# A change to a kernel

A Trainium2 kernel in raw Bass. Each change is traced through the code before it is run; then its result is given, and at the end why.

## The inputs

From the reference program:

~~~python
D_MODEL = 1024
BATCH = 1
SEQ = 512
DEPTH = 1
DEC_BATCH = 8
DEC_SEQ = 4
PAST_LEN = 512
PAGE_SIZE = 128
ATTN_W = D_MODEL // 2
POOL_W = D_MODEL - ATTN_W
HEAD_DIM = 64
QK_HEAD = 2 * HEAD_DIM
VAL_DIM = 2 * HEAD_DIM
N_HEADS = ATTN_W // VAL_DIM
QK_W = N_HEADS * QK_HEAD
POOL_WINDOWS = (2, 4, 8, 16)
N_POOL_GROUPS = len(POOL_WINDOWS)
POOL_GROUP_W = POOL_W // N_POOL_GROUPS
POOL_BUF = max(POOL_WINDOWS) - 1
IN_W = POOL_W + 2 * QK_W + N_HEADS * VAL_DIM
MIX_W = POOL_W + N_HEADS * VAL_DIM
N_EXPERTS = 32
TOP_K = 4
D_FF = D_MODEL
SWIGLU_LIMIT = 7.0
SWIGLU_ALPHA = 1.702
EXPERT_BLOCK = 128
Q_BLOCK = 128
RMS_EPS = 1e-6
NEG_INF = -1e30
kernel_name = 'hymba_pool_diffattn_moe_step'
_drawn_inputs = setup_inputs
def setup_inputs(seed: int = 0) -> dict:
    key = jax.random.key(seed)
    ks = jax.random.split(key, 26)
    f32 = jnp.float32
    n_pages = PAST_LEN // PAGE_SIZE
    n_used = DEC_BATCH * n_pages
    n_phys = n_used + max(1, n_used // 4)
    def nrm(k, shape, s):
        return jax.random.normal(k, shape, f32) * s
    page_table = jax.random.permutation(ks[5], n_phys)[:n_used].reshape(DEC_BATCH, n_pages).astype(jnp.int32)
    return {
        'x_prompt': nrm(ks[0], (BATCH, SEQ, D_MODEL), 1.0),
        'x_sample': nrm(ks[1], (DEC_BATCH, DEC_SEQ, D_MODEL), 1.0),
        'state_pool': nrm(ks[2], (DEPTH, DEC_BATCH, POOL_BUF, POOL_W), 1.0),
        'cache_k': nrm(ks[3], (DEPTH, n_phys, PAGE_SIZE, N_HEADS, QK_HEAD), 1.0),
        'cache_v': nrm(ks[4], (DEPTH, n_phys, PAGE_SIZE, N_HEADS, VAL_DIM), 1.0),
        'page_table': page_table,
        'norm1_g': 1.0 + nrm(ks[6], (DEPTH, D_MODEL), 0.02),
        'w_in': nrm(ks[7], (DEPTH, D_MODEL, IN_W), D_MODEL ** -0.5),
        'pool_w': nrm(ks[8], (DEPTH, N_POOL_GROUPS, POOL_GROUP_W, POOL_GROUP_W), POOL_GROUP_W ** -0.5),
        'pool_scale': 1.0 + nrm(ks[9], (DEPTH, POOL_W), 0.1),
        'lambda_q1': nrm(ks[10], (DEPTH, HEAD_DIM), 0.1),
        'lambda_k1': nrm(ks[11], (DEPTH, HEAD_DIM), 0.1),
        'lambda_q2': nrm(ks[12], (DEPTH, HEAD_DIM), 0.1),
        'lambda_k2': nrm(ks[13], (DEPTH, HEAD_DIM), 0.1),
        'subln_g': 1.0 + nrm(ks[14], (DEPTH, VAL_DIM), 0.02),
        'w_out': nrm(ks[15], (DEPTH, MIX_W, D_MODEL), MIX_W ** -0.5),
        'norm2_g': 1.0 + nrm(ks[16], (DEPTH, D_MODEL), 0.02),
        'router_w': nrm(ks[17], (DEPTH, D_MODEL, N_EXPERTS), D_MODEL ** -0.5),
        'router_b': nrm(ks[18], (DEPTH, N_EXPERTS), 0.01),
        'w1': nrm(ks[19], (DEPTH, N_EXPERTS, D_MODEL, 2 * D_FF), D_MODEL ** -0.5),
        'b1': nrm(ks[20], (DEPTH, N_EXPERTS, 2 * D_FF), 0.01),
        'w2': nrm(ks[21], (DEPTH, N_EXPERTS, D_FF, D_MODEL), D_FF ** -0.5),
        'b2': nrm(ks[22], (DEPTH, N_EXPERTS, D_MODEL), 0.01),
        'normf_g': 1.0 + nrm(ks[23], (D_MODEL,), 0.02),
    }
def setup_inputs(seed=0):
    import zlib
    import numpy as np
    out = dict(_drawn_inputs(seed))
    spreads = {}
    factors = {'lambda_q1': 3.948, 'b1': 8.0, 'b2': 8.0, 'normf_g': 2.903}
    for name, (base, spread) in spreads.items():
        noise = np.random.default_rng([zlib.crc32(name.encode()), seed]).standard_normal(out[name].shape)
        drawn = base * np.exp(spread * noise) if base else spread * noise
        out[name] = jnp.asarray(drawn.astype(out[name].dtype))
    for name, factor in factors.items():
        out[name] = (out[name] * factor).astype(out[name].dtype)
    return out
~~~

## The kernel

This version passes the check below. Parts that the changes do not touch are left out, as marked.

~~~python
import math
from contextlib import ExitStack
import numpy as np
import concourse.bass as bass
from concourse import mybir
ALU = mybir.AluOpType
ACT = mybir.ActivationFunctionType
F32 = mybir.dt.float32
F32R = mybir.dt.float32r
I32 = mybir.dt.int32
U32 = mybir.dt.uint32
AX = mybir.AxisListType.X
P = 128
D = 1024
SEQ = 512
NB = 8
NS = 4
NTOK = SEQ + NB * NS
TILES = [(0, 128), (128, 128), (256, 128), (384, 128), (512, 32)]
NT = len(TILES)
H = 4
HD = 64
PAST = 512
PAGES = 4
POOLW = 512
BUF = 15
NE = 32
TOPK = 4
KT = D // P
EPS = 1e-6
LAMBDA_INIT = 0.2
LIMIT = 7.0
GATED_TOP = 7.0 / (1.0 + math.exp(-1.702 * 7.0))
WINDOWS = (2, 4, 8, 16)
SLOPES = [2.0 ** (-8.0 * (h + 1) / H) for h in range(H)]
MASKED = 1e34
RAW, RAW_OWN, RING = 6, 4, 4
CH = 2048
W1C, W2C = 8, 4
PER = W1C + W2C
PRO = 12
TABLE = NE + 3
SPARE = NE + 2
UNUSED = 65536.0
A_V, A_QT, A_KT, A_DIST = 0, 2560, 4736, 6912
A_KN, A_BAND, A_US = 8000, 10560, 12352
A_XN, A_SQ1 = 8000, 9024
A_P, A_A, A_AT, A_ON, A_SQ = 8000, 10048, 11072, 12096, 12608
A_S, A_PT = 10240, 11328
A_H, A_XG, A_OH = 0, 5120, 6144
A_ACT, A_L, A_RAW = 7168, 8192, 9216
A_G2, A_H2T, A_SQ2, A_RW = 8192, 6144, 9216, 5120
A_RT, A_TRI, A_CUM = 5376, 5888, 10240
A_LAM, A_GSUB = 12864, 13120
ARENA = 13312
FINAL = (4, 0, 1, 2, 3)
SLOT_H = (0, 1, 3, 4, 2)
C_ID, C_IOTA = 0, 128
C_TOK = C_IOTA + 640
C_NEGM, C_M0, C_M1, C_SLOPE = C_TOK + 5, C_TOK + 6, C_TOK + 7, C_TOK + 8
C_EYE = C_TOK + 9
C_EPS = C_EYE + NE
NCONST = C_EPS + 1
# ... lines 64 to 110 left out
UNITS = units()
LAST_UNIT = [max(i for i, u in enumerate(UNITS) if u[0] == c) + 1 for c in range(8)]
def build(nc, a):
# ... lines 114 to 117 left out
    h2_dram = nc.dram_tensor("h2_rows", [NTOK, D], F32).ap()
    y_dram = nc.dram_tensor("expert_rows", [NTOK * TOPK, D], F32).ap()
    with ExitStack() as ctx:
        def sb(name, shape, dt=F32):
            return ctx.enter_context(nc.sbuf_tensor(name, shape, dt))
        def sem(name):
            return ctx.enter_context(nc.semaphore(name))
# ... lines 125 to 129 left out
        ar = sb("arena", [P, ARENA])
# ... lines 131 to 134 left out
        st = sb("stats", [P, 64])
# ... lines 136 to 150 left out
        ps = ctx.enter_context(nc.psum_tensor("ps", [P, 8, 512], F32))
        def A(at, *shape):
            n = int(np.prod(shape))
            v = ar[:, at:at + n]
            if len(shape) == 2:
                v = v.rearrange("p (a b) -> p a b", a=shape[0])
            if len(shape) == 3:
                v = v.rearrange("p (a b c) -> p a b c", a=shape[0], b=shape[1])
            return v
        ident = cst[:, C_ID:C_ID + P]
# ... lines 161 to 163 left out
        before = A(A_CUM, NT + 1, NE)
        tri, ones = A(A_TRI, P), A(A_TRI + P, P)
        iota = cst[:, C_IOTA:C_IOTA + 640]
        v_nat, q_t, k_t = A(A_V, NT, 512), A(A_QT, H, NTOK), A(A_KT, H, NTOK)
# ... lines 168 to 176 left out
        page = raw[:, 0:3, :].rearrange("p s (a n) -> p (s a) n", a=4)
        kt_s, q_blk = raw[:, 3, 0:1024].rearrange("p (a n) -> p a n", a=2), raw[:, 3, 1024:2048].rearrange("p (a n) -> p a n", a=32)
        pr = A(A_P, 4, 512)
        aa, at_sb = A(A_A, 2, 512), A(A_AT, 2, 512)
        o_nat, o_sq = A(A_ON, 512), A(A_SQ, 512)
        s_smp, p_t = A(A_S, 2, 544), A(A_PT, 2, 5, 64)
        p_cols = A(A_PT, 2 * 5 * 64 + 32)
        h_res, xg = A(A_H, NT, D), A(A_XG, D)
        onehot = t_hi[:, 0:NT, 3 * P:4 * P]
        vals_c = t_hi[:, NT, 3 * P:3 * P + 2 * NT].rearrange("p (t b) -> p t b", b=2)
# ... lines 187 to 195 left out
        choices += [y[:, i:i + 2, :].rearrange("p s n -> p (s n)").bitcast(F32) for y, i in ((hi, 0), (hi, 2), (lo, 0))]
        def y_fin(t):
            return raw[:, t // 2, D * (t % 2):D * (t % 2) + D]
        def sample_cols(y, t):
            return y[:, 4:8, 512 + 16 * t:528 + 16 * t].rearrange("p h (b q) -> p h b q", q=NS)
        def every_32(src):
            return src.rearrange("p h (b x) -> p h b x", x=32)[:, :, :, 0:NS]
# ... lines 203 to 214 left out
        s_dve, s_act_c, s_pool_c = sem("dve_chain"), sem("act_chain"), sem("pool_chain")
# ... lines 216 to 218 left out
        s_d, s_de, s_po, s_ph, s_pl = sem("pool_diff"), sem("pool_diff_out"), sem("pool_lin"), sem("pool_hi"), sem("pool_lo")
        s_sc, s_sb, s_mx, s_e = sem("scores_done"), sem("scores_biased"), sem("max_done"), sem("exp_done")
        s_a, s_atr, s_ate, s_pv = sem("weights_done"), sem("weights_transposed"), sem("weights_t_out"), sem("pv_done")
        s_oc = sem("o_copied")
        s_os, s_or, s_on, s_ot, s_oh_, s_ol = (sem(n) for n in ("o_squares", "o_root", "o_normed", "o_transposed", "o_hi", "o_lo"))
        s_pg = [sem(f"pages_loaded{i}") for i in range(3)]
        s_qb, s_kp, s_kc, s_sss = sem("q_blocks"), sem("pages_used"), sem("page_t_out"), sem("sample_scores")
        s_smx, s_se, s_sa, s_ptr, s_pe = (sem(n) for n in ("sample_max", "sample_exp", "sample_weights", "sample_wt", "sample_wt_out"))
        s_xr, s_w, s_he = [sem(f"x_reloaded{i}") for i in range(3)], sem("w_out_unit"), sem("h_unit")
        s_n2, s_r2, s_h2, s_h2d, s_h2t, s_h2e, s_lg, s_lge = (sem(n) for n in ("n2_squares", "n2_root", "h2_done", "h2_stored", "h2_transposed", "h2t_out", "router_done", "logits_out"))
        s_gm, s_ge, s_sel, s_rk, s_tab = sem("gate_max"), sem("gate_exp"), sem("selected"), sem("ranks"), sem("tables_done")
# ... lines 230 to 247 left out
        def first(m):
            return PRO + W1C + PER * (m - 1)
        def second(m):
            return PRO + W1C + PER * m + W1C
        EXTRA = PRO + PER * NE
# ... lines 253 to 402 left out
        def _(pool):
# ... lines 404 to 431 left out
            def reload_x(t, signal):
                src, r = x_in[t]
                n = TILES[t][1]
                pool.dma_start(h_res[0:n, SLOT_H[t], :], src[r:r + n, :]).then_inc(signal, 16)
            reload_x(0, s_xr[0])
            reload_x(1, s_xr[0])
            pool.wait_ge(s_qb, 2)
            pool.wait_ge(s_sss, NB * H)
            reload_x(2, s_xr[1])
            reload_x(3, s_xr[1])
            pool.dma_start(g2, a["norm2_g"].to_broadcast([P, D])).then_inc(s_late2, 16)
            pool.dma_start(rbias, a["router_b"].to_broadcast([P, NE])).then_inc(s_late2, 16)
# ... lines 444 to 523 left out
        def _(act_e):
            def gate_exp(t):
                n = TILES[t][1]
                act_e.wait_ge(s_gm, t + 1)
                act_e.activation(gate[0:n, t, :], top[0:n, 0:4], ACT.Exp, bias=st[0:n, 44:45], accum_out=st[0:n, 45:46]).then_inc(s_ge, 1)
# ... lines 529 to 598 left out
            def o_root(i, n):
                act_e.wait_ge(s_os, i + 1)
                act_e.activation(st[0:n, 28:32], st[0:n, 28:32], ACT.Sqrt, scale=1.0 / P, bias=eps[0:n]).then_inc(s_or, 1)
            def o_hi(i):
                act_e.wait_ge(s_ot, i + 1)
                src = ps[:, 7, :].rearrange("p (h c) -> p h c", c=P)
                if i < 4:
                    act_e.activation(t_hi[:, 4:8, P * i:P * i + P], src, ACT.Copy).then_inc(s_oh_, 1)
                else:
                    act_e.activation(sample_cols(t_hi, i - 4), every_32(src), ACT.Copy).then_inc(s_oh_, 1)
            def weights_t(i):
                nk = P * (i // 4 + 1)
                act_e.wait_ge(s_atr, i + 1)
                if i >= 2:
                    act_e.wait_ge(s_pv, i - 1)
                act_e.activation(at_sb[:, i % 2, 0:nk], ps[:, 4 + i % 2, 0:nk], ACT.Copy).then_inc(s_ate, 1)
            for i in range(17):
                if i < 16:
                    nk = P * (i // 4 + 1)
                    act_e.wait_ge(s_mx, i + 1)
                    for c in range(2):
                        w = pr[:, 2 * (i % 2) + c, 0:nk]
                        e = act_e.activation(w, w, ACT.Exp, bias=st[:, 20 + 2 * (i % 2) + c:21 + 2 * (i % 2) + c],
                                             accum_out=st[:, 24 + 2 * (i % 2) + c:25 + 2 * (i % 2) + c])
                    e.then_inc(s_e, 1)
                if i >= 1:
                    weights_t(i - 1)
                    if i >= 6 and i % 4 == 2:
                        o_root(i // 4 - 1, P)
                    if i >= 8 and i % 4 == 0:
                        o_hi(i // 4 - 2)
            o_root(3, P)
            act_e.wait_ge(s_ust, 32)
            def sample_exp(t):
                act_e.wait_ge(s_smx, t + 1)
                act_e.activation(s_smp[:, t, :], s_smp[:, t, :], ACT.Exp, bias=st[:, 32 + t:33 + t], accum_out=st[:, 34 + t:35 + t]).then_inc(s_se, 1)
            for m in range(NB * H):
                act_e.wait_ge(s_kp, m + 1)
                if m >= 2:
                    act_e.wait_ge(s_sss, m - 1)
                act_e.activation(kt_s[:, m % 2, :], ps[:, m % 3, :], ACT.Copy).then_inc(s_kc, 1)
                if m == 5:
                    o_hi(3)
                if m == 20:
                    sample_exp(0)
            sample_exp(1)
            start = Chunks(PRO, 0)
            def norm2_sums(t):
                n = TILES[t][1]
                act_e.wait_ge(s_he, 4 * t + 4)
                act_e.activation(sq2[0:n, :], h_res[0:n, SLOT_H[t], :], ACT.Square, accum_out=st[0:n, 36 + t:37 + t]).then_inc(s_n2, 1)
                act_e.wait_ge(s_n2, t + 1)
                act_e.activation(st[0:n, 36 + t:37 + t], st[0:n, 36 + t:37 + t], ACT.Sqrt, scale=1.0 / D, bias=eps[0:n]).then_inc(s_r2, 1)
            def h2_out(t):
                n = TILES[t][1]
                act_e.wait_ge(s_h2t, t + 1)
                if t >= 2:
                    act_e.wait_ge(s_lg, t - 1)
                src = ps[:, 0:2, :].rearrange("p b (k c) -> p (b k) c", c=P)[:, :, 0:n]
                act_e.activation(h2_t[:, t % 2, :].rearrange("p (k c) -> p k c", c=P)[:, :, 0:n], src, ACT.Copy).then_inc(s_h2e, 1)
            o_root(4, P)
            norm2_sums(0)
            norm2_sums(1)
            o_hi(4)
            norm2_sums(2)
            h2_out(0)
            o_root(5, P)
            norm2_sums(3)
            o_hi(5)
            h2_out(1)
            gate_exp(0)
            h2_out(2)
            gate_exp(1)
            act_e.activation(st[:, 60:61], eps, ACT.Sqrt)
            norm2_sums(4)
            act_e.activation(st[:, 61:62], eps, ACT.Exp)
            h2_out(3)
            h2_out(4)
            gate_exp(2)
            gate_exp(3)
            gate_exp(4)
            def expert_hi(ck, j):
                act_e.wait_ge(s_pc, ck.number(j) - PRO - RING + 1)
                split_hi(ck.raw_slot(j), ck.slot(j), ck.loaded(j))
# ... lines 683 to 777 left out
        def _(v):
            chain = [0]
            def link(ins):
                chain[0] += 1
                ins.then_inc(s_dve, 1)
                v.wait_ge(s_dve, chain[0])
# ... lines 784 to 840 left out
            def o_squares(i):
                if i > 0:
                    v.wait_ge(s_ot, i)
                v.tensor_copy(o_nat, ps[:, 6, :]).then_inc(s_oc, 1)
                v.wait_ge(s_oc, i + 1)
                link(v.tensor_tensor(o_sq, o_nat, o_nat, ALU.mult))
                v.tensor_reduce(st[:, 28:32], o_sq.rearrange("p (h c) -> p h c", c=P), AX, ALU.add).then_inc(s_os, 1)
            def o_norm(i):
                ov = o_nat.rearrange("p (h c) -> p h c", c=P)
                v.wait_ge(s_or, i + 1)
                link(v.reciprocal(st[:, 28:32], st[:, 28:32]))
                link(v.tensor_tensor(ov, ov, st[:, 28:32].unsqueeze(2).to_broadcast([P, 4, P]), ALU.mult))
                v.tensor_tensor(ov, ov, gsub.unsqueeze(1).to_broadcast([P, 4, P]), ALU.mult).then_inc(s_on, 1)
            def o_lo(i):
                v.wait_ge(s_oh_, i + 1)
                src = ps[:, 7, :].rearrange("p (h c) -> p h c", c=P)
                if i < 4:
                    v.tensor_tensor(t_lo[:, 4:8, P * i:P * i + P], src, t_hi[:, 4:8, P * i:P * i + P].bitcast(F32), ALU.subtract).then_inc(s_ol, 1)
                else:
                    v.tensor_tensor(sample_cols(t_lo, i - 4), every_32(src), sample_cols(t_hi, i - 4).bitcast(F32), ALU.subtract).then_inc(s_ol, 1)
            def bias_max(i):
                qt, h = i // 4, i % 4
                nk = P * (qt + 1)
                v.wait_ge(s_sc, i + 1)
                p2 = 2 * (i % 2)
                for c in range(2):
                    e = v.scalar_tensor_tensor(out=pr[:, p2 + c, 0:nk], in0=dist[:, 384 - P * qt:384 - P * qt + nk], scalar=-SLOPES[h],
                                               in1=ps[:, p2 + c, 0:nk], op0=ALU.mult, op1=ALU.add)
                e.then_inc(s_sb, 1)
                v.wait_ge(s_sb, i + 1)
                v.tensor_reduce(st[:, 20 + p2:22 + p2], pr[:, p2:p2 + 2, 0:nk], AX, ALU.max, negate=True).then_inc(s_mx, 1)
            def weights(i):
# ... lines 873 to 883 left out
            def sample_queries():
                v.wait_ge(s_qb, 1)
                for h in range(H):
                    for c in range(2):
                        rows = slice(HD * c, HD * c + HD)
                        dst = q_blk.rearrange("p (b h) n -> p b h n", h=H)[rows, :, h, 8 * h + 4 * c:8 * h + 4 * c + 4]
                        last = v.tensor_copy(dst, q_t[rows, h, 512:544].rearrange("p (b q) -> p b q", q=NS))
                last.then_inc(s_qb, 1)
            v.wait_ge(s_outp, 16 * 5)
            v.wait_ge(s_ust, 32)
            bias_max(0)
            for i in range(16):
                if i + 1 < 16:
                    bias_max(i + 1)
                weights(i)
                if i == 2:
                    sample_queries()
                if i % 4 == 1 and i >= 5:
                    v.wait_ge(s_pv, i - 1)
                    o_squares(i // 4 - 1)
                if i % 4 == 2 and i >= 6:
                    o_norm(i // 4 - 1)
                if i % 4 == 0 and i >= 8:
                    o_lo(i // 4 - 2)
            o_lo(2)
            v.wait_ge(s_pv, 16)
            o_squares(3)
            o_norm(3)
            o_lo(3)
            def sample_softmax(t):
                v.wait_ge(s_sss, 16 * (t + 1))
                v.scalar_tensor_tensor(out=s_smp[:, t, 0:512], in0=dist_s[:, 0:512], scalar=cst[:, C_SLOPE:C_SLOPE + 1],
                                       in1=ps[:, 4 + t, :], op0=ALU.mult, op1=ALU.add)
                link(v.scalar_tensor_tensor(out=s_smp[:, t, 512:544], in0=dist_s[:, 512 + 32 * t:544 + 32 * t], scalar=cst[:, C_SLOPE:C_SLOPE + 1],
                                            in1=ps[:, 3 + 3 * t, 0:32], op0=ALU.mult, op1=ALU.add))
                v.tensor_reduce(st[:, 32 + t:33 + t], s_smp[:, t, :], AX, ALU.max, negate=True).then_inc(s_smx, 1)
                v.wait_ge(s_se, t + 1)
                link(v.reciprocal(st[:, 34 + t:35 + t], st[:, 34 + t:35 + t]))
                link(v.tensor_tensor(st[:, 34 + t:35 + t], st[:, 34 + t:35 + t], st[:, 18:19], ALU.mult))
                v.tensor_scalar(s_smp[:, t, :], s_smp[:, t, :], st[:, 34 + t:35 + t], None, ALU.mult).then_inc(s_sa, 1)
            def sample_weights(t):
                v.wait_ge(s_ptr, t + 1)
                v.wait_ge(s_pcz, 1)
                w = ps[:, 0 + t, :].rearrange("p (k x c q) -> p k x c q", k=4, c=2, q=NS)
                for k in range(4):
                    e = v.tensor_copy(p_t[:, t, k, :].rearrange("p (x q) -> p x q", q=NS), w[:, k, :, 0, :])
                wn = ps[0:32, 2 + 3 * t, 0:P].rearrange("p (x c q) -> p x c q", c=2, q=NS)
                pn = p_t[0:32, t, 4, :].rearrange("p (x q) -> p x q", q=NS)
                link(v.tensor_copy(pn, wn[:, :, 0, :]))
                for k in range(4):
                    v.tensor_tensor(p_t[:, t, k, :].rearrange("p (x q) -> p x q", q=NS), p_t[:, t, k, :].rearrange("p (x q) -> p x q", q=NS), w[:, k, :, 1, :], ALU.add)
                v.tensor_tensor(pn, pn, wn[:, :, 1, :], ALU.add).then_inc(s_pe, 1)
            def residual(t, chunks=range(4)):
                n = TILES[t][1]
                v.wait_ge(s_xr[t // 2], 16 if t == 4 else 32)
                for c in chunks:
                    i = 4 * t + c
                    v.wait_ge(s_w, i + 1)
                    dst = h_res[0:n, SLOT_H[t], 256 * c:256 * c + 256]
                    v.tensor_tensor(dst, ps[0:n, 3 + i % 2, 0:256], dst, ALU.add).then_inc(s_he, 1)
            def norm2(t):
                n = TILES[t][1]
                v.wait_ge(s_r2, t + 1)
                link(v.reciprocal(st[0:n, 36 + t:37 + t], st[0:n, 36 + t:37 + t]))
                if t >= 2:
                    v.wait_ge(s_h2t, t - 1)
                    v.wait_ge(s_h2d, 16 * (t - 1))
                v.scalar_tensor_tensor(out=h2[0:n, t % 2, :], in0=h_res[0:n, SLOT_H[t], :], scalar=st[0:n, 36 + t:37 + t], in1=g2[0:n, :],
                                       op0=ALU.mult, op1=ALU.mult).then_inc(s_h2, 1)
# ... lines 953 to 974 left out
                v.tensor_scalar(gate[0:n, t, :], gate[0:n, t, :], st[0:n, 46:47], None, ALU.mult).then_inc(s_sel, 1)
            sample_softmax(0)
            sample_softmax(1)
            sample_weights(0)
            residual(0)
            v.wait_ge(s_kp, NB * H + 4 * H)
            o_squares(4)
            o_norm(4)
            sample_weights(1)
            residual(1)
            start = Chunks(PRO, 0)
            v.wait_ge(s_late2, 64)
            v.memset(before[:, 0, :], 0.0)
            link(v.memset(sel, 0.0))
            norm2(0)
            o_lo(4)
            residual(2)
            norm2(1)
            v.wait_ge(s_kp, 2 * NB * H)
            o_squares(5)
            o_norm(5)
            residual(3)
            o_lo(5)
            norm2(2)
            choose(0)
            residual(4, (0, 1))
            norm2(3)
            choose(1)
            residual(4, (2, 3))
            norm2(4)
            choose(2)
            choose(3)
            choose(4)
            v.wait_ge(s_rk, 1)
# ... lines 1009 to 1129 left out
        def _(pe):
# ... lines 1131 to 1206 left out
            def scores(i):
                qt, h = i // 4, i % 4
                nk = P * (qt + 1)
                if i >= 2:
                    pe.wait_ge(s_sb, i - 1)
                for c in range(2):
                    rows = slice(HD * c, HD * c + HD)
                    last = pe.matmul(ps[:, 2 * (i % 2) + c, 0:nk], q_t[rows, h, P * qt:P * qt + P], k_t[rows, h, 0:nk], start=True, stop=True)
                last.then_inc(s_sc, 1)
            def o_transposes(i, n):
                pe.wait_ge(s_on, i + 1)
                if i:
                    pe.wait_ge(s_ol, i)
                for h in range(H):
                    last = pe.transpose(ps[:, 7, P * h:P * h + n], o_nat[0:n, P * h:P * h + P], ident[0:n, 0:n])
                last.then_inc(s_ot, 1)
            pe.wait_ge(s_pl, 4)
            scores(0)
            scores(1)
            for i in range(17):
                if i < 16:
                    if i + 2 < 16:
                        scores(i + 2)
                    pe.wait_ge(s_a, i + 1)
                    if i >= 2:
                        pe.wait_ge(s_ate, i - 1)
                    for k in range(i // 4 + 1):
                        last = pe.transpose(ps[:, 4 + i % 2, P * k:P * k + P], aa[:, i % 2, P * k:P * k + P], ident)
                    last.then_inc(s_atr, 1)
                if i >= 1:
                    qt, h = (i - 1) // 4, (i - 1) % 4
                    if h == 0 and qt:
                        pe.wait_ge(s_oc, qt)
                    if h == 2 and qt:
                        o_transposes(qt - 1, P)
                    pe.wait_ge(s_ate, i)
                    for k in range(qt + 1):
                        last = pe.matmul(ps[:, 6, P * h:P * h + P], at_sb[:, (i - 1) % 2, P * k:P * k + P], v_nat[:, k, P * h:P * h + P], start=k == 0, stop=k == qt)
                    last.then_inc(s_pv, 1)
            def page_transposes(m):
                b, h = m // H, m % H
                if h == 0:
                    pe.wait_ge(s_pg[b % 3], 64 * (b // 3 + 1))
                if m >= 3:
                    pe.wait_ge(s_kc, m - 2)
                for k in range(PAGES):
                    last = pe.transpose(ps[:, m % 3, P * k:P * k + P], page[:, PAGES * (b % 3) + k, P * h:P * h + P], ident)
                last.then_inc(s_kp, 1)
            pe.wait_ge(s_qb, 2)
            pe.wait_ge(s_sb, 16)
            pe.wait_ge(s_ate, 16)
            page_transposes(0)
            for m in range(NB * H):
                b, h = m // H, m % H
                if m == 5:
                    o_transposes(3, P)
                if m + 1 < NB * H:
                    page_transposes(m + 1)
                pe.wait_ge(s_kc, m + 1)
                rows = slice(32 * (b % 4), 32 * (b % 4) + 32)
                pe.matmul(ps[rows, 4 + b // 4, :], q_blk[:, m, :], kt_s[:, m % 2, :], start=h == 0, stop=h == H - 1,
                          tile_position=(0, 32 * (b % 4)))
                pe.matmul(ps[rows, 3 + 3 * (b // 4), 0:32], q_blk[:, m, :], k_t[:, h, 512:544], start=h == 0, stop=h == H - 1,
                          tile_position=(0, 32 * (b % 4))).then_inc(s_sss, 1)
            def sample_transposes(t):
                pe.wait_ge(s_sa, t + 1)
                pe.wait_ge(s_kc, NB * H)
                for k in range(PAGES):
                    pe.transpose(ps[:, t, P * k:P * k + P], s_smp[:, t, P * k:P * k + P], ident)
                pe.transpose(ps[0:32, 2 + 3 * t, 0:P], s_smp[:, t, 512:544], ident).then_inc(s_ptr, 1)
            def sample_values(b):
                t, s = b // 4, NB + b
                pe.wait_ge(s_pe, t + 1)
                pe.wait_ge(s_pg[s % 3], 64 * (s // 3 + 1))
                if b % 4 == 0:
                    pe.wait_ge(s_oc, 4 + t)
                for h in range(H):
                    x = 5 * 64 * t + NS * (H * (b % 4) + h)
                    rows = slice(32 * (b % 4), 32 * (b % 4) + 32)
                    out = ps[rows, 6, P * h:P * h + P]
                    for k in range(PAGES):
                        pe.matmul(out, p_cols[:, x + 64 * k:x + 64 * k + 32], page[:, PAGES * (s % 3) + k, P * h:P * h + P],
                                  start=k == 0, stop=False, tile_position=(0, 32 * (b % 4)))
                    pe.matmul(out, p_cols[0:32, x + 256:x + 288], v_nat[0:32, 4, P * h:P * h + P],
                              start=False, stop=True, tile_position=(0, 32 * (b % 4))).then_inc(s_kp, 1)
            def out_product(t, chunks=range(4)):
                pe.wait_ge(s_ol, t + 1 if t < 4 else 6)
                for c in chunks:
                    i = 4 * t + c
                    if t == 0:
                        pe.wait_ge(s_lo, 8 + c + 1)
                    if i >= 2:
                        pe.wait_ge(s_he, i - 1)
                    w = [wv[0][(8 + c) % RING], wv[1][(8 + c) % RING]]
                    for k in range(KT):
                        last = three(ps[:, 3 + i % 2, 0:256], [y[:, k, P * t:P * t + P] for y in (t_hi, t_lo)],
                                     [y[:, k, :] for y in w], k == 0, k == KT - 1)
                    last.then_inc(s_w, 1)
            def h2_transposes(t):
                n = TILES[t][1]
                pe.wait_ge(s_h2, t + 1)
                if t >= 1:
                    pe.wait_ge(s_h2e, t)
                for k in range(KT):
                    last = pe.transpose(ps[:, k // 4, P * (k % 4):P * (k % 4) + n], h2[0:n, t % 2, P * k:P * k + P], ident[0:n, 0:n])
                last.then_inc(s_h2t, 1)
            def router(t):
                n = TILES[t][1]
                pe.wait_ge(s_h2e, t + 1)
                if t >= 2:
                    pe.wait_ge(s_lge, t - 1)
                hv = h2_t[:, t % 2, :].rearrange("p (k c) -> p k c", c=P)
                for k in range(KT):
                    last = pe.matmul(ps[0:n, 2 + 3 * (t % 2), 0:NE], hv[:, k, 0:n], rw[:, k, :], start=k == 0, stop=k == KT - 1)
                last.then_inc(s_lg, 1)
            for t in range(2):
                sample_transposes(t)
                out_product(t, (0, 1))
                sample_values(4 * t)
                out_product(t, (2, 3))
                for b in range(4 * t + 1, 4 * t + 4):
                    sample_values(b)
            o_transposes(4, P)
            out_product(2)
            pe.wait_ge(s_late2, 64)
            h2_transposes(0)
            out_product(3)
            router(0)
            o_transposes(5, P)
            h2_transposes(1)
            out_product(4, (0, 1))
            router(1)
            h2_transposes(2)
            out_product(4, (2, 3))
            router(2)
            h2_transposes(3)
            h2_transposes(4)
            router(3)
            router(4)
            pe.wait_ge(s_cum, NT)
            pe.matmul(ps[:, 0, 0:(NT + 1) * NE], ones, before.rearrange("p t e -> p (t e)"), start=True, stop=False)
# ... lines 1348 to 1452 left out
_OUTS = [
# ... lines 1454 to 1458 left out
def program(nc, shapes):
    aps = {n: nc.dram_tensor(n, s, mybir.dt.from_np(t), kind="ExternalInput").ap() for n, (s, t) in shapes.items()}
    for n, s in _OUTS:
        aps[n] = nc.dram_tensor("out_" + n, s, F32, kind="ExternalOutput").ap()
    build(nc, aps)
# ... lines 1464 to 1473 left out
~~~

## The check

Each version is built for the chip and then run in the instruction-level simulator with its race detector on. The run must end, and the outputs must be finite and agree with the reference within bounds. A version can fail by a data race, a semaphore race, a deadlock, NaN or inf, wrong values, a read of memory that it has not written, or a refusal by the build. The simulator fills memory that was never written with NaN and refuses most reads of bytes that still belong to an earlier tile.

## Change 1, to the kernel above

~~~diff
--- before.py
+++ after.py
@@ -24,6 +24,7 @@
 PAGES = 4
 POOLW = 512
 BUF = 15
+P_STEP = 5 * 64 + 32
 NE = 32
 TOPK = 4
 KT = D // P
@@ -179,8 +180,8 @@
         pr = A(A_P, 4, 512)
         aa, at_sb = A(A_A, 2, 512), A(A_AT, 2, 512)
         o_nat, o_sq = A(A_ON, 512), A(A_SQ, 512)
-        s_smp, p_t = A(A_S, 2, 544), A(A_PT, 2, 5, 64)
-        p_cols = A(A_PT, 2 * 5 * 64 + 32)
+        s_smp, p_cols = A(A_S, 2, 544), A(A_PT, 2 * P_STEP)
+        p_t = [p_cols[:, P_STEP * t:P_STEP * t + 5 * 64].rearrange("p (k n) -> p k n", k=5) for t in range(2)]
         h_res, xg = A(A_H, NT, D), A(A_XG, D)
         onehot = t_hi[:, 0:NT, 3 * P:4 * P]
         vals_c = t_hi[:, NT, 3 * P:3 * P + 2 * NT].rearrange("p (t b) -> p t b", b=2)
@@ -196,6 +197,9 @@
         choices += [y[:, i:i + 2, :].rearrange("p s n -> p (s n)").bitcast(F32) for y, i in ((hi, 0), (hi, 2), (lo, 0))]
         def y_fin(t):
             return raw[:, t // 2, D * (t % 2):D * (t % 2) + D]
+        B_AT, B_PV, B_KT = 2, 3, 4
+        def o_bank(i):
+            return 5 if i < 4 else 7
         def sample_cols(y, t):
             return y[:, 4:8, 512 + 16 * t:528 + 16 * t].rearrange("p h (b q) -> p h b q", q=NS)
         def every_32(src):
@@ -223,6 +227,7 @@
         s_os, s_or, s_on, s_ot, s_oh_, s_ol = (sem(n) for n in ("o_squares", "o_root", "o_normed", "o_transposed", "o_hi", "o_lo"))
         s_pg = [sem(f"pages_loaded{i}") for i in range(3)]
         s_qb, s_kp, s_kc, s_sss = sem("q_blocks"), sem("pages_used"), sem("page_t_out"), sem("sample_scores")
+        s_nk = sem("new_key_scores")
         s_smx, s_se, s_sa, s_ptr, s_pe = (sem(n) for n in ("sample_max", "sample_exp", "sample_weights", "sample_wt", "sample_wt_out"))
         s_xr, s_w, s_he = [sem(f"x_reloaded{i}") for i in range(3)], sem("w_out_unit"), sem("h_unit")
         s_n2, s_r2, s_h2, s_h2d, s_h2t, s_h2e, s_lg, s_lge = (sem(n) for n in ("n2_squares", "n2_root", "h2_done", "h2_stored", "h2_transposed", "h2t_out", "router_done", "logits_out"))
@@ -437,6 +442,7 @@
             reload_x(1, s_xr[0])
             pool.wait_ge(s_qb, 2)
             pool.wait_ge(s_sss, NB * H)
+            pool.wait_ge(s_nk, 1)
             reload_x(2, s_xr[1])
             reload_x(3, s_xr[1])
             pool.dma_start(g2, a["norm2_g"].to_broadcast([P, D])).then_inc(s_late2, 16)
@@ -601,47 +607,51 @@
                 act_e.activation(st[0:n, 28:32], st[0:n, 28:32], ACT.Sqrt, scale=1.0 / P, bias=eps[0:n]).then_inc(s_or, 1)
             def o_hi(i):
                 act_e.wait_ge(s_ot, i + 1)
-                src = ps[:, 7, :].rearrange("p (h c) -> p h c", c=P)
+                src = ps[:, o_bank(i), :].rearrange("p (h c) -> p h c", c=P)
                 if i < 4:
                     act_e.activation(t_hi[:, 4:8, P * i:P * i + P], src, ACT.Copy).then_inc(s_oh_, 1)
                 else:
                     act_e.activation(sample_cols(t_hi, i - 4), every_32(src), ACT.Copy).then_inc(s_oh_, 1)
+            def exponents(i):
+                nk = P * (i // 4 + 1)
+                act_e.wait_ge(s_mx, i + 1)
+                for c in range(2):
+                    w = pr[:, 2 * (i % 2) + c, 0:nk]
+                    e = act_e.activation(w, w, ACT.Exp, bias=st[:, 20 + 2 * (i % 2) + c:21 + 2 * (i % 2) + c],
+                                         accum_out=st[:, 24 + 2 * (i % 2) + c:25 + 2 * (i % 2) + c])
+                e.then_inc(s_e, 1)
             def weights_t(i):
                 nk = P * (i // 4 + 1)
                 act_e.wait_ge(s_atr, i + 1)
                 if i >= 2:
                     act_e.wait_ge(s_pv, i - 1)
-                act_e.activation(at_sb[:, i % 2, 0:nk], ps[:, 4 + i % 2, 0:nk], ACT.Copy).then_inc(s_ate, 1)
-            for i in range(17):
-                if i < 16:
-                    nk = P * (i // 4 + 1)
-                    act_e.wait_ge(s_mx, i + 1)
-                    for c in range(2):
-                        w = pr[:, 2 * (i % 2) + c, 0:nk]
-                        e = act_e.activation(w, w, ACT.Exp, bias=st[:, 20 + 2 * (i % 2) + c:21 + 2 * (i % 2) + c],
-                                             accum_out=st[:, 24 + 2 * (i % 2) + c:25 + 2 * (i % 2) + c])
-                    e.then_inc(s_e, 1)
-                if i >= 1:
-                    weights_t(i - 1)
-                    if i >= 6 and i % 4 == 2:
-                        o_root(i // 4 - 1, P)
-                    if i >= 8 and i % 4 == 0:
-                        o_hi(i // 4 - 2)
-            o_root(3, P)
+                act_e.activation(at_sb[:, i % 2, 0:nk], ps[:, B_AT, 0:nk], ACT.Copy).then_inc(s_ate, 1)
+            def page_t(m):
+                act_e.wait_ge(s_kp, m + 1)
+                if m >= 2:
+                    act_e.wait_ge(s_sss, m - 1)
+                act_e.activation(kt_s[:, m % 2, :], ps[:, B_KT, :], ACT.Copy).then_inc(s_kc, 1)
+            page_t(0)
+            page_t(1)
+            for i in range(16):
+                exponents(i)
+                if i < 15:
+                    page_t(2 * i + 2)
+                weights_t(i)
+                if i < 15:
+                    page_t(2 * i + 3)
+                if i >= 5 and i % 4 == 1:
+                    o_root(i // 4 - 1, P)
+                if i >= 7 and i % 4 == 3:
+                    o_hi(i // 4 - 1)
             act_e.wait_ge(s_ust, 32)
             def sample_exp(t):
                 act_e.wait_ge(s_smx, t + 1)
                 act_e.activation(s_smp[:, t, :], s_smp[:, t, :], ACT.Exp, bias=st[:, 32 + t:33 + t], accum_out=st[:, 34 + t:35 + t]).then_inc(s_se, 1)
-            for m in range(NB * H):
-                act_e.wait_ge(s_kp, m + 1)
-                if m >= 2:
-                    act_e.wait_ge(s_sss, m - 1)
-                act_e.activation(kt_s[:, m % 2, :], ps[:, m % 3, :], ACT.Copy).then_inc(s_kc, 1)
-                if m == 5:
-                    o_hi(3)
-                if m == 20:
-                    sample_exp(0)
+            sample_exp(0)
             sample_exp(1)
+            o_root(3, P)
+            o_hi(3)
             start = Chunks(PRO, 0)
             def norm2_sums(t):
                 n = TILES[t][1]
@@ -656,25 +666,25 @@
                     act_e.wait_ge(s_lg, t - 1)
                 src = ps[:, 0:2, :].rearrange("p b (k c) -> p (b k) c", c=P)[:, :, 0:n]
                 act_e.activation(h2_t[:, t % 2, :].rearrange("p (k c) -> p k c", c=P)[:, :, 0:n], src, ACT.Copy).then_inc(s_h2e, 1)
-            o_root(4, P)
             norm2_sums(0)
             norm2_sums(1)
-            o_hi(4)
+            o_root(4, P)
             norm2_sums(2)
             h2_out(0)
-            o_root(5, P)
-            norm2_sums(3)
-            o_hi(5)
             h2_out(1)
             gate_exp(0)
+            gate_exp(1)
+            o_root(5, P)
+            o_hi(4)
             h2_out(2)
-            gate_exp(1)
+            o_hi(5)
+            norm2_sums(3)
+            gate_exp(2)
+            h2_out(3)
             act_e.activation(st[:, 60:61], eps, ACT.Sqrt)
             norm2_sums(4)
             act_e.activation(st[:, 61:62], eps, ACT.Exp)
-            h2_out(3)
             h2_out(4)
-            gate_exp(2)
             gate_exp(3)
             gate_exp(4)
             def expert_hi(ck, j):
@@ -841,7 +851,7 @@
             def o_squares(i):
                 if i > 0:
                     v.wait_ge(s_ot, i)
-                v.tensor_copy(o_nat, ps[:, 6, :]).then_inc(s_oc, 1)
+                v.tensor_copy(o_nat, ps[:, B_PV if i < 4 else 6, :]).then_inc(s_oc, 1)
                 v.wait_ge(s_oc, i + 1)
                 link(v.tensor_tensor(o_sq, o_nat, o_nat, ALU.mult))
                 v.tensor_reduce(st[:, 28:32], o_sq.rearrange("p (h c) -> p h c", c=P), AX, ALU.add).then_inc(s_os, 1)
@@ -853,7 +863,7 @@
                 v.tensor_tensor(ov, ov, gsub.unsqueeze(1).to_broadcast([P, 4, P]), ALU.mult).then_inc(s_on, 1)
             def o_lo(i):
                 v.wait_ge(s_oh_, i + 1)
-                src = ps[:, 7, :].rearrange("p (h c) -> p h c", c=P)
+                src = ps[:, o_bank(i), :].rearrange("p (h c) -> p h c", c=P)
                 if i < 4:
                     v.tensor_tensor(t_lo[:, 4:8, P * i:P * i + P], src, t_hi[:, 4:8, P * i:P * i + P].bitcast(F32), ALU.subtract).then_inc(s_ol, 1)
                 else:
@@ -865,7 +875,7 @@
                 p2 = 2 * (i % 2)
                 for c in range(2):
                     e = v.scalar_tensor_tensor(out=pr[:, p2 + c, 0:nk], in0=dist[:, 384 - P * qt:384 - P * qt + nk], scalar=-SLOPES[h],
-                                               in1=ps[:, p2 + c, 0:nk], op0=ALU.mult, op1=ALU.add)
+                                               in1=ps[:, c, 0:nk], op0=ALU.mult, op1=ALU.add)
                 e.then_inc(s_sb, 1)
                 v.wait_ge(s_sb, i + 1)
                 v.tensor_reduce(st[:, 20 + p2:22 + p2], pr[:, p2:p2 + 2, 0:nk], AX, ALU.max, negate=True).then_inc(s_mx, 1)
@@ -892,30 +902,27 @@
             v.wait_ge(s_outp, 16 * 5)
             v.wait_ge(s_ust, 32)
             bias_max(0)
+            sample_queries()
             for i in range(16):
                 if i + 1 < 16:
                     bias_max(i + 1)
                 weights(i)
-                if i == 2:
-                    sample_queries()
+                if i % 4 == 0 and i >= 4:
+                    v.wait_ge(s_pv, i)
+                    o_squares(i // 4 - 1)
                 if i % 4 == 1 and i >= 5:
-                    v.wait_ge(s_pv, i - 1)
-                    o_squares(i // 4 - 1)
-                if i % 4 == 2 and i >= 6:
                     o_norm(i // 4 - 1)
-                if i % 4 == 0 and i >= 8:
-                    o_lo(i // 4 - 2)
-            o_lo(2)
+                if i % 4 == 3 and i >= 7:
+                    o_lo(i // 4 - 1)
             v.wait_ge(s_pv, 16)
             o_squares(3)
-            o_norm(3)
-            o_lo(3)
             def sample_softmax(t):
                 v.wait_ge(s_sss, 16 * (t + 1))
+                v.wait_ge(s_nk, 1)
                 v.scalar_tensor_tensor(out=s_smp[:, t, 0:512], in0=dist_s[:, 0:512], scalar=cst[:, C_SLOPE:C_SLOPE + 1],
-                                       in1=ps[:, 4 + t, :], op0=ALU.mult, op1=ALU.add)
+                                       in1=ps[:, 6 + t, :], op0=ALU.mult, op1=ALU.add)
                 link(v.scalar_tensor_tensor(out=s_smp[:, t, 512:544], in0=dist_s[:, 512 + 32 * t:544 + 32 * t], scalar=cst[:, C_SLOPE:C_SLOPE + 1],
-                                            in1=ps[:, 3 + 3 * t, 0:32], op0=ALU.mult, op1=ALU.add))
+                                            in1=ps[:, B_AT, 32 * t:32 * t + 32], op0=ALU.mult, op1=ALU.add))
                 v.tensor_reduce(st[:, 32 + t:33 + t], s_smp[:, t, :], AX, ALU.max, negate=True).then_inc(s_smx, 1)
                 v.wait_ge(s_se, t + 1)
                 link(v.reciprocal(st[:, 34 + t:35 + t], st[:, 34 + t:35 + t]))
@@ -926,12 +933,12 @@
                 v.wait_ge(s_pcz, 1)
                 w = ps[:, 0 + t, :].rearrange("p (k x c q) -> p k x c q", k=4, c=2, q=NS)
                 for k in range(4):
-                    e = v.tensor_copy(p_t[:, t, k, :].rearrange("p (x q) -> p x q", q=NS), w[:, k, :, 0, :])
+                    e = v.tensor_copy(p_t[t][:, k, :].rearrange("p (x q) -> p x q", q=NS), w[:, k, :, 0, :])
                 wn = ps[0:32, 2 + 3 * t, 0:P].rearrange("p (x c q) -> p x c q", c=2, q=NS)
-                pn = p_t[0:32, t, 4, :].rearrange("p (x q) -> p x q", q=NS)
+                pn = p_t[t][0:32, 4, :].rearrange("p (x q) -> p x q", q=NS)
                 link(v.tensor_copy(pn, wn[:, :, 0, :]))
                 for k in range(4):
-                    v.tensor_tensor(p_t[:, t, k, :].rearrange("p (x q) -> p x q", q=NS), p_t[:, t, k, :].rearrange("p (x q) -> p x q", q=NS), w[:, k, :, 1, :], ALU.add)
+                    v.tensor_tensor(p_t[t][:, k, :].rearrange("p (x q) -> p x q", q=NS), p_t[t][:, k, :].rearrange("p (x q) -> p x q", q=NS), w[:, k, :, 1, :], ALU.add)
                 v.tensor_tensor(pn, pn, wn[:, :, 1, :], ALU.add).then_inc(s_pe, 1)
             def residual(t, chunks=range(4)):
                 n = TILES[t][1]
@@ -975,34 +982,35 @@
                 v.tensor_scalar(gate[0:n, t, :], gate[0:n, t, :], st[0:n, 46:47], None, ALU.mult).then_inc(s_sel, 1)
             sample_softmax(0)
             sample_softmax(1)
+            o_norm(3)
+            residual(0)
+            o_lo(3)
             sample_weights(0)
-            residual(0)
-            v.wait_ge(s_kp, NB * H + 4 * H)
-            o_squares(4)
-            o_norm(4)
-            sample_weights(1)
-            residual(1)
             start = Chunks(PRO, 0)
             v.wait_ge(s_late2, 64)
             v.memset(before[:, 0, :], 0.0)
             link(v.memset(sel, 0.0))
             norm2(0)
-            o_lo(4)
+            residual(1)
+            sample_weights(1)
+            norm2(1)
+            v.wait_ge(s_kp, NB * H + 4 * H)
+            o_squares(4)
             residual(2)
-            norm2(1)
+            o_norm(4)
+            norm2(2)
+            choose(0)
+            choose(1)
             v.wait_ge(s_kp, 2 * NB * H)
             o_squares(5)
             o_norm(5)
+            o_lo(4)
             residual(3)
             o_lo(5)
-            norm2(2)
-            choose(0)
-            residual(4, (0, 1))
             norm2(3)
-            choose(1)
-            residual(4, (2, 3))
+            choose(2)
+            residual(4)
             norm2(4)
-            choose(2)
             choose(3)
             choose(4)
             v.wait_ge(s_rk, 1)
@@ -1207,70 +1215,84 @@
             def scores(i):
                 qt, h = i // 4, i % 4
                 nk = P * (qt + 1)
-                if i >= 2:
-                    pe.wait_ge(s_sb, i - 1)
+                if i >= 1:
+                    pe.wait_ge(s_sb, i)
                 for c in range(2):
                     rows = slice(HD * c, HD * c + HD)
-                    last = pe.matmul(ps[:, 2 * (i % 2) + c, 0:nk], q_t[rows, h, P * qt:P * qt + P], k_t[rows, h, 0:nk], start=True, stop=True)
+                    last = pe.matmul(ps[:, c, 0:nk], q_t[rows, h, P * qt:P * qt + P], k_t[rows, h, 0:nk], start=True, stop=True)
                 last.then_inc(s_sc, 1)
+            def weight_transposes(i):
+                pe.wait_ge(s_a, i + 1)
+                if i >= 1:
+                    pe.wait_ge(s_ate, i)
+                for k in range(i // 4 + 1):
+                    last = pe.transpose(ps[:, B_AT, P * k:P * k + P], aa[:, i % 2, P * k:P * k + P], ident)
+                last.then_inc(s_atr, 1)
             def o_transposes(i, n):
                 pe.wait_ge(s_on, i + 1)
                 if i:
                     pe.wait_ge(s_ol, i)
                 for h in range(H):
-                    last = pe.transpose(ps[:, 7, P * h:P * h + n], o_nat[0:n, P * h:P * h + P], ident[0:n, 0:n])
+                    last = pe.transpose(ps[:, o_bank(i), P * h:P * h + n], o_nat[0:n, P * h:P * h + P], ident[0:n, 0:n])
                 last.then_inc(s_ot, 1)
-            pe.wait_ge(s_pl, 4)
-            scores(0)
-            scores(1)
-            for i in range(17):
-                if i < 16:
-                    if i + 2 < 16:
-                        scores(i + 2)
-                    pe.wait_ge(s_a, i + 1)
-                    if i >= 2:
-                        pe.wait_ge(s_ate, i - 1)
-                    for k in range(i // 4 + 1):
-                        last = pe.transpose(ps[:, 4 + i % 2, P * k:P * k + P], aa[:, i % 2, P * k:P * k + P], ident)
-                    last.then_inc(s_atr, 1)
-                if i >= 1:
-                    qt, h = (i - 1) // 4, (i - 1) % 4
-                    if h == 0 and qt:
-                        pe.wait_ge(s_oc, qt)
-                    if h == 2 and qt:
-                        o_transposes(qt - 1, P)
-                    pe.wait_ge(s_ate, i)
-                    for k in range(qt + 1):
-                        last = pe.matmul(ps[:, 6, P * h:P * h + P], at_sb[:, (i - 1) % 2, P * k:P * k + P], v_nat[:, k, P * h:P * h + P], start=k == 0, stop=k == qt)
-                    last.then_inc(s_pv, 1)
+            def values(i):
+                qt, h = i // 4, i % 4
+                if h == 0 and qt:
+                    pe.wait_ge(s_oc, qt)
+                if h == 1 and qt:
+                    o_transposes(qt - 1, P)
+                pe.wait_ge(s_ate, i + 1)
+                for k in range(qt + 1):
+                    last = pe.matmul(ps[:, B_PV, P * h:P * h + P], at_sb[:, i % 2, P * k:P * k + P], v_nat[:, k, P * h:P * h + P], start=k == 0, stop=k == qt)
+                last.then_inc(s_pv, 1)
             def page_transposes(m):
                 b, h = m // H, m % H
                 if h == 0:
                     pe.wait_ge(s_pg[b % 3], 64 * (b // 3 + 1))
-                if m >= 3:
-                    pe.wait_ge(s_kc, m - 2)
+                if m >= 1:
+                    pe.wait_ge(s_kc, m)
                 for k in range(PAGES):
-                    last = pe.transpose(ps[:, m % 3, P * k:P * k + P], page[:, PAGES * (b % 3) + k, P * h:P * h + P], ident)
+                    last = pe.transpose(ps[:, B_KT, P * k:P * k + P], page[:, PAGES * (b % 3) + k, P * h:P * h + P], ident)
                 last.then_inc(s_kp, 1)
-            pe.wait_ge(s_qb, 2)
-            pe.wait_ge(s_sb, 16)
-            pe.wait_ge(s_ate, 16)
-            page_transposes(0)
-            for m in range(NB * H):
+            def sample_scores(m):
                 b, h = m // H, m % H
-                if m == 5:
-                    o_transposes(3, P)
                 if m + 1 < NB * H:
                     page_transposes(m + 1)
+                if m == 0:
+                    pe.wait_ge(s_qb, 2)
                 pe.wait_ge(s_kc, m + 1)
                 rows = slice(32 * (b % 4), 32 * (b % 4) + 32)
-                pe.matmul(ps[rows, 4 + b // 4, :], q_blk[:, m, :], kt_s[:, m % 2, :], start=h == 0, stop=h == H - 1,
-                          tile_position=(0, 32 * (b % 4)))
-                pe.matmul(ps[rows, 3 + 3 * (b // 4), 0:32], q_blk[:, m, :], k_t[:, h, 512:544], start=h == 0, stop=h == H - 1,
+                pe.matmul(ps[rows, 6 + b // 4, :], q_blk[:, m, :], kt_s[:, m % 2, :], start=h == 0, stop=h == H - 1,
                           tile_position=(0, 32 * (b % 4))).then_inc(s_sss, 1)
+            def new_key_scores():
+                pe.wait_ge(s_ate, 16)
+                for m in range(NB * H):
+                    b, h = m // H, m % H
+                    rows = slice(32 * (b % 4), 32 * (b % 4) + 32)
+                    last = pe.matmul(ps[rows, B_AT, 32 * (b // 4):32 * (b // 4) + 32], q_blk[:, m, :], k_t[:, h, 512:544], start=h == 0, stop=h == H - 1,
+                                     tile_position=(0, 32 * (b % 4)))
+                last.then_inc(s_nk, 1)
+            pe.wait_ge(s_pl, 4)
+            scores(0)
+            page_transposes(0)
+            scores(1)
+            sample_scores(0)
+            sample_scores(1)
+            for i in range(16):
+                if i + 2 < 16:
+                    scores(i + 2)
+                if i >= 1:
+                    values(i - 1)
+                if i < 15:
+                    sample_scores(2 * i + 2)
+                weight_transposes(i)
+                if i < 15:
+                    sample_scores(2 * i + 3)
+            values(15)
+            new_key_scores()
             def sample_transposes(t):
                 pe.wait_ge(s_sa, t + 1)
-                pe.wait_ge(s_kc, NB * H)
+                pe.wait_ge(s_smx, 2)
                 for k in range(PAGES):
                     pe.transpose(ps[:, t, P * k:P * k + P], s_smp[:, t, P * k:P * k + P], ident)
                 pe.transpose(ps[0:32, 2 + 3 * t, 0:P], s_smp[:, t, 512:544], ident).then_inc(s_ptr, 1)
@@ -1281,7 +1303,7 @@
                 if b % 4 == 0:
                     pe.wait_ge(s_oc, 4 + t)
                 for h in range(H):
-                    x = 5 * 64 * t + NS * (H * (b % 4) + h)
+                    x = P_STEP * t + NS * (H * (b % 4) + h)
                     rows = slice(32 * (b % 4), 32 * (b % 4) + 32)
                     out = ps[rows, 6, P * h:P * h + P]
                     for k in range(PAGES):
@@ -1290,6 +1312,8 @@
                     pe.matmul(out, p_cols[0:32, x + 256:x + 288], v_nat[0:32, 4, P * h:P * h + P],
                               start=False, stop=True, tile_position=(0, 32 * (b % 4))).then_inc(s_kp, 1)
             def out_product(t, chunks=range(4)):
+                if t == 0:
+                    pe.wait_ge(s_oc, 4)
                 pe.wait_ge(s_ol, t + 1 if t < 4 else 6)
                 for c in chunks:
                     i = 4 * t + c
@@ -1305,6 +1329,8 @@
             def h2_transposes(t):
                 n = TILES[t][1]
                 pe.wait_ge(s_h2, t + 1)
+                if t == 0:
+                    pe.wait_ge(s_pe, 2)
                 if t >= 1:
                     pe.wait_ge(s_h2e, t)
                 for k in range(KT):
@@ -1319,29 +1345,35 @@
                 for k in range(KT):
                     last = pe.matmul(ps[0:n, 2 + 3 * (t % 2), 0:NE], hv[:, k, 0:n], rw[:, k, :], start=k == 0, stop=k == KT - 1)
                 last.then_inc(s_lg, 1)
-            for t in range(2):
-                sample_transposes(t)
-                out_product(t, (0, 1))
-                sample_values(4 * t)
-                out_product(t, (2, 3))
-                for b in range(4 * t + 1, 4 * t + 4):
-                    sample_values(b)
-            o_transposes(4, P)
+            out_product(0)
+            o_transposes(3, P)
+            sample_transposes(0)
+            out_product(1)
+            sample_transposes(1)
+            for b in range(4):
+                sample_values(b)
             out_product(2)
             pe.wait_ge(s_late2, 64)
             h2_transposes(0)
-            out_product(3)
+            sample_values(4)
             router(0)
+            sample_values(5)
+            h2_transposes(1)
+            sample_values(6)
+            router(1)
+            sample_values(7)
+            o_transposes(4, P)
+            out_product(3, (0, 1))
+            h2_transposes(2)
+            out_product(3, (2, 3))
             o_transposes(5, P)
-            h2_transposes(1)
+            router(2)
             out_product(4, (0, 1))
-            router(1)
-            h2_transposes(2)
-            out_product(4, (2, 3))
-            router(2)
             h2_transposes(3)
+            out_product(4, (2,))
+            router(3)
+            out_product(4, (3,))
             h2_transposes(4)
-            router(3)
             router(4)
             pe.wait_ge(s_cum, NT)
             pe.matmul(ps[:, 0, 0:(NT + 1) * NE], ones, before.rearrange("p t e -> p (t e)"), start=True, stop=False)
~~~

### Trace

1. Hunks in order.
 - `P_STEP` = 352. `p_cols` is 704 wide and `p_t` becomes a list of two views.
 - Bank names: `B_AT`=2, `B_PV`=3, `B_KT`=4; `o_bank` is 5 for i<4, else 7.
 - New semaphore `s_nk`; the pool queue waits on it before `reload_x(2)`.
 - Act: `page_t` is interleaved with `exponents` and `weights_t`; the tail is reordered.
 - DVE: scores are read from banks 0/1, `sample_queries` runs earlier, sample scores come from banks 6/7 and 2, and the tail is reordered.
 - PE: single buffers for scores, weight transposes and page transposes; `sample_scores` is interleaved; `new_key_scores` is added; waits are added in `out_product` and `h2_transposes`; the tail is reordered.

2. Space and padding. `p_cols` spans 11328..12032, below `o_nat` at 12096. The largest read is t=0, b=3, h=3: x=60, so `x + 256:x + 288` is 316..348, inside 352. The old layout ran into t=1's columns, which `sample_weights(1)` may now write during `sample_values(0..3)`; the pad separates them. The fill behind `s_pcz` is left out, and so is its wait; every printed user carries the new names.

3. Attention loop, start. PE: `scores(0)`, pt(0), `scores(1)` (needs `s_sb` 1), sample 0 (pt(1) needs `s_kc` 1, then `s_qb` 2), sample 1 (pt(2) needs `s_kc` 2). Act supplies page_t(0) and page_t(1) first. DVE runs `bias_max(0)` and then `sample_queries`, so `s_qb` 2 needs only the pool's increment. No cycle.

4. Middle trip, i=6. `scores(8)` needs `s_sb` 8, from `bias_max(7)` in DVE trip 6, which needs scores(7) from PE trip 5. `values(5)` runs `o_transposes(0)`, needing `s_on` 1 from DVE trip 5; that needs `o_root(0)` from Act trip 5, after page_t(13). pt(13) came in sample_scores(12), before `weight_transposes(5)`. Then sample 14 needs `s_kc` 15 = page_t(14), which Act issues after `exponents(6)`. All of these lie earlier.

5. Last trips. At i=14, samples 30 and 31 use page_t(30) and page_t(31); i=15 has neither on either engine. `o_lo(2)` runs at DVE i=15 after `weights(15)`; `o_hi(2)` runs at Act i=15 and needs `s_ot` 3, from `values(13)` in PE trip 14. It closes.

6. Single buffers. Bank 2: `weight_transposes(i)` waits `s_ate` i. Bank 4: pt(m) waits `s_kc` m. Banks 0/1: `scores(i)` waits `s_sb` i, carried by the second of two DVE reads. `kt_s` slot m%2: page_t(m) waits `s_sss` m-1, so sample m-2 has finished. `at_sb` keeps `s_pv` i-1. Bank 3 keeps `s_oc` qt at h==0. `o_nat` keeps `s_ot`.

7. Is accumulation damaged in bank 2 by `new_key_scores`? Sequences b and b+4 share a quadrant in different columns. The Trainium skill's PSUM page says a first matmul clears written-bits over bank × quadrant but leaves data. Group b finishes all four heads before b+4 starts, so its data survive. Groups in banks 6/7 lie in separate quadrants per b, also sequential. Sound.

8. The moved `s_sss` increment no longer covers k_t's columns. Tiles 2 and 3 reload into arena 3072..5120, over q_t and k_t; the new `pool.wait_ge(s_nk, 1)` stands first. `sample_softmax` waits on `s_nk` too. Any reader on an unseen queue is not judged.

9. Does `sample_transposes(1)` overwrite bank 5 before `o_lo(3)` reads it? Its own waits, `s_sa` 2 and `s_smx` 2, precede `o_lo(3)` on DVE. But `out_product(1)` stands before it, and its chunk i=6 waits `s_he` 5, the first increment of `residual(1)`, issued after `o_lo(3)`. The skill's PSUM page calls the VectorE queue strict FIFO, and `o_lo(3)` itself waited for `o_hi(3)`. The overwrite is thereby excluded.

10. Other tail banks. `out_product(0)` writes bank 3 after `s_oc` 4, and bank 4 after PE saw `s_kc` 32. Banks 2, 0 and 1 for `sample_transposes` follow `s_smx` 2 and `s_sa`. `h2_transposes(0)` takes banks 0/1 after `s_pe` 2, which also frees 2 and 5 for the routers. Bank 6: `sample_values(0)` waits `s_pe` 1, after softmax; `sample_values(4)` waits `s_oc` 5. Bank 7: `o_transposes(5)` waits `s_ol` 5.

11. The memset of `before` (10240..10432) now precedes `sample_transposes(1)`. It overlaps only s_smp t=0 (10240..10784), whose transpose is behind `s_ptr` 1 in `sample_weights(0)`. The place of `sel` is left out.

12. Tail deadlock, first half. `residual(0)` runs against `out_product(0)`, then `o_transposes(3)` lets `o_hi(3)` and `o_lo(3)` go. `sample_weights(0)` uses `sample_transposes(0)`, before `out_product(1)`. `norm2(0)` needs `s_he` 4. `residual(1)` pairs with `out_product(1)`; then `sample_weights(1)`. `s_kp` 48 comes from values 0..3, `o_squares(4)` follows, and `out_product(2)` chunk i=10 needs `s_he` 9, from `residual(2)` next.

13. Second half. Act's `h2_out(1)` needs `h2_transposes(1)`, which needs `norm2(1)`; `choose(0)` and `choose(1)` follow routers 0 and 1, both before `sample_values(7)`. `s_kp` 64, `o_squares(5)` (needs `s_ot` 5), `o_norm(5)`, `o_lo(4)`; then `residual(3)` releases chunk i=14 (`s_he` 13). `o_transposes(5)` needs `s_on` 6 and `s_ol` 5. `choose(2)` needs `router(2)` and `gate_exp(2)`, both before anything requiring `s_he` 17. `router(3)` needs `h2_out(3)`, after `gate_exp(2)`. `norm2_sums(4)` needs `s_he` 20 from `out_product(4, (3,))`; `h2_transposes(4)` and `router(4)` come last, and `gate_exp(3)` follows `h2_out(4)`. No loop.

14. Removed wait: `s_qb` 2 stood before page_transposes(0); now page_t(0) may write `kt_s` in raw slot 3 with only `s_pl` 4 and `s_pg` behind it. Chunk 9 of the prologue would use slot 3 if slots go by j % 6. When its low half is read is left out, so this stays a residual risk without a printed conflict. `q_blk` itself remains guarded by `if m == 0: pe.wait_ge(s_qb, 2)`. An early hold on page loads in the unseen queue is the other such risk.

15. Forecast: the printed code orders every new bank and buffer use and has no cycle. The riskiest new access is bank 5 in `sample_transposes(1)`, closed by `pe.wait_ge(s_he, i - 1)` in `out_product(1)`. What remains is the early `kt_s` write against unseen prologue reads, which would be a data race. A pass is expected.

Verdict before the run: it passes the check (chance of passing: 70 in 100).

### Result

The version passed the check. It also gave the right result on a Trainium2 chip.

## Why change 1 passed

A near version failed with a data race:

~~~text
RaceCondition: Single-core race (core 0)
READ(arena) without proper synchronization with prior op WRITE(arena) which is DVE instruction #238, but this READ is only synchronized with DVE instructions through #230.
Prior Instruction I-2629 : DVE TensorTensor wait:S[dve_chain]>=80 out=[dt.float32@arena_set+11648:[[13312, 128], [1, 64]]] in=[dt.float32@arena_set+11648:[[13312, 128], [1, 64]], dt.float32@ps_set+516:[[4096, 128], [8, 16], [1, 4]]] op=AluOpType.add 
[cut]
~~~

From that version to this one:

~~~diff
--- before.py
+++ after.py
@@ -25,4 +25,5 @@
 POOLW = 512
 BUF = 15
+P_STEP = 5 * 64 + 32
 NE = 32
 TOPK = 4
@@ -180,6 +181,6 @@
         aa, at_sb = A(A_A, 2, 512), A(A_AT, 2, 512)
         o_nat, o_sq = A(A_ON, 512), A(A_SQ, 512)
-        s_smp, p_t = A(A_S, 2, 544), A(A_PT, 2, 5, 64)
-        p_cols = A(A_PT, 2 * 5 * 64 + 32)
+        s_smp, p_cols = A(A_S, 2, 544), A(A_PT, 2 * P_STEP)
+        p_t = [p_cols[:, P_STEP * t:P_STEP * t + 5 * 64].rearrange("p (k n) -> p k n", k=5) for t in range(2)]
         h_res, xg = A(A_H, NT, D), A(A_XG, D)
         onehot = t_hi[:, 0:NT, 3 * P:4 * P]
@@ -933,10 +934,10 @@
                 w = ps[:, 0 + t, :].rearrange("p (k x c q) -> p k x c q", k=4, c=2, q=NS)
                 for k in range(4):
-                    e = v.tensor_copy(p_t[:, t, k, :].rearrange("p (x q) -> p x q", q=NS), w[:, k, :, 0, :])
+                    e = v.tensor_copy(p_t[t][:, k, :].rearrange("p (x q) -> p x q", q=NS), w[:, k, :, 0, :])
                 wn = ps[0:32, 2 + 3 * t, 0:P].rearrange("p (x c q) -> p x c q", c=2, q=NS)
-                pn = p_t[0:32, t, 4, :].rearrange("p (x q) -> p x q", q=NS)
+                pn = p_t[t][0:32, 4, :].rearrange("p (x q) -> p x q", q=NS)
                 link(v.tensor_copy(pn, wn[:, :, 0, :]))
                 for k in range(4):
-                    v.tensor_tensor(p_t[:, t, k, :].rearrange("p (x q) -> p x q", q=NS), p_t[:, t, k, :].rearrange("p (x q) -> p x q", q=NS), w[:, k, :, 1, :], ALU.add)
+                    v.tensor_tensor(p_t[t][:, k, :].rearrange("p (x q) -> p x q", q=NS), p_t[t][:, k, :].rearrange("p (x q) -> p x q", q=NS), w[:, k, :, 1, :], ALU.add)
                 v.tensor_tensor(pn, pn, wn[:, :, 1, :], ALU.add).then_inc(s_pe, 1)
             def residual(t, chunks=range(4)):
@@ -1303,5 +1304,5 @@
                     pe.wait_ge(s_oc, 4 + t)
                 for h in range(H):
-                    x = 5 * 64 * t + NS * (H * (b % 4) + h)
+                    x = P_STEP * t + NS * (H * (b % 4) + h)
                     rows = slice(32 * (b % 4), 32 * (b % 4) + 32)
                     out = ps[rows, 6, P * h:P * h + P]
~~~

The weak place is the stationary operand of the last matmul in `sample_values`, `p_cols[0:32, x + 256:x + 288]`. It takes 32 columns although one head uses 4. With t = 0 and b = 3, h = 3, x is 60 and the read covers 316..348, while table 0 has 320 columns. The line that keeps this right is `P_STEP = 5 * 64 + 32`: table 1 starts at 352, and its own largest read ends at 700 of 704.

Without the pad, table 1 began at 320. The message names a DVE write at arena 11648, which is 11328 + 320, reading bank 1 at 516. That is `sample_weights(1)`, k = 0, c = 1. The reader is cut; of the printed reads that reach these columns, only that matmul for b = 2 or 3 (x ≥ 36) runs without a wait for `s_pe` 2. The latest DVE increment that PE has waited for by then is `s_he` 6, in `out_product(1)`; it comes from `residual(1)`, which stands before `sample_weights(1)`.

The old kernel had the same overrun. There `sample_transposes(1)` followed `sample_values(0)` to `sample_values(3)` on PE, so `v.wait_ge(s_ptr, t + 1)` held the write back, and so did `v.wait_ge(s_kp, NB * H + 4 * H)`, which stood before `sample_weights(1)` on DVE. The new order issues the transposes first and puts `sample_weights(1)` ahead of that `s_kp` wait.

The rule, taken from the message, is that a read must be ordered with a write to the same bytes. The overrun feeds only columns 4 and up, whose output rows `every_32` drops, so harm on a chip is unlikely (not run).

The trace in hindsight. The forecast was right. Step 2 decided it: its 316..348 and "the pad separates them" name the fault that the near version shows, although step 15 ranked bank 5 as the riskiest access. Step 11 is false twice. The "memset of `before` (10240..10432)" writes only `before[:, 0, :]`, 10240..10272; 192 columns is the whole view. It also "overlaps only s_smp t=0" wrongly: `aa` slot 0 is 10048..10560, its last use closed by `s_ate` 16 before `s_nk`. Step 14 rested on left-out lines and guessed that slots go by j % 6; the pass settles that doubt for the simulator's race check. Step 2 also leaned on the unseen fill behind `s_pcz`, and step 3 on the unseen pool increment of `s_qb`.

To carry over. When a reordering issues a producer for the next table before the last readers of the current one, compare each reader's full slice width, unused columns included, with the table's pitch.
